# A change to a kernel

A Trainium2 kernel in raw Bass. Each change is traced through the code before it is run; then its result is given, and at the end why.

## The inputs

From the reference program:

~~~python
D_MODEL = 1024
BATCH = 1
SEQ = 256
DEPTH = 2
ATTN_HEADS = 16
HEAD_DIM = 64
ATTN_WIDTH = ATTN_HEADS * HEAD_DIM
IDX_HEADS = 8
IDX_DIM = 64
IDX_SCALE = (IDX_HEADS ** -0.5) * (IDX_DIM ** -0.5)
TOPK_MAX = 256
Q_BLOCK = 128
ROPE_THETA = 10000.0
D_INNER = 2 * D_MODEL
SSM_HEAD_DIM = 64
SSM_HEADS = D_INNER // SSM_HEAD_DIM
SSM_GROUPS = 4
HEADS_PER_GROUP = SSM_HEADS // SSM_GROUPS
D_STATE = 128
SSM_CONV = 4
SSM_CHUNK = 256
XBC_WIDTH = D_INNER + 2 * SSM_GROUPS * D_STATE
D_FF = 2816
FFN_CONV = 3
EPS = 1e-6
SPLITS = (ATTN_WIDTH, ATTN_WIDTH, ATTN_WIDTH, IDX_HEADS * IDX_DIM, IDX_DIM, IDX_HEADS,
          D_INNER, XBC_WIDTH, SSM_HEADS, D_MODEL, D_MODEL)
IN_WIDTH = sum(SPLITS)
SPLIT_POINTS = tuple(int(v) for v in np.cumsum(SPLITS)[:-1])
MLA_HEADS = 8
MLA_NOPE = 64
MLA_ROPE = 32
MLA_QK = MLA_NOPE + MLA_ROPE
MLA_V = 64
MLA_Q_RANK = 384
MLA_KV_RANK = 256
ROPE_BASE = 10000.0
GLA_HEADS = 4
GLA_DK = 64
GLA_DV = 128
GLA_GATE_RANK = 16
GLA_TAU = 16.0
def setup_inputs(seed=0):
    out = dict(first_inputs(seed))
    for name, value in second_inputs(seed + 1).items():
        if name != "x":
            out[name + "_2"] = value
    return out
def setup_inputs(seed=0):
    import zlib
    import numpy as np
    out = dict(_drawn_inputs(seed))
    spreads = {}
    factors = {'q_norm_g': 6.884,
     'k_norm_g': 6.712,
     'ssm_conv_b': 8.0,
     'd_skip': 3.078,
     'ffn_conv_b': 8.0,
     'norm1_g_2': 3.066,
     'mla_q_norm_g_2': 8.0,
     'mla_kv_norm_g_2': 8.0,
     'mla_q_head_g_2': 8.0,
     'mla_k_head_g_2': 8.0,
     'gla_b_gate_2': 3.114,
     'gla_out_g_2': 6.472,
     's5_lam_re_2': 64.0,
     's5_lam_im_2': 24.192,
     's5_b_re_2': 33.864,
     's5_b_im_2': 34.128,
     's5_c_re_2': 34.016,
     's5_c_im_2': 34.672,
     's5_log_dt_2': 25.488,
     's5_b_glu_2': 62.724,
     'gate_b_2': 8.0,
     'norm2_g_2': 4.225}
    for name, (base, spread) in spreads.items():
        noise = np.random.default_rng([zlib.crc32(name.encode()), seed]).standard_normal(out[name].shape)
        drawn = base * np.exp(spread * noise) if base else spread * noise
        out[name] = __import__('jax').numpy.asarray(drawn.astype(out[name].dtype))
    for name, factor in factors.items():
        out[name] = (out[name] * factor).astype(out[name].dtype)
    return out
~~~

## The kernel

This version passes the check below. Parts that the changes do not touch are left out, as marked.

~~~python
from contextlib import ExitStack
import numpy as np
import concourse.bass as bass
from concourse import mybir
F32 = mybir.dt.float32
F32R = mybir.dt.float32r
I32 = mybir.dt.int32
ACT = mybir.ActivationFunctionType
ALU = mybir.AluOpType
T = 256
NEG = -1e30
GONE = -3e38
SLOT = 1024
NSLOT = 5
NHALF = 4
# ... lines 16 to 24 left out
def vec_columns():
    at, n = {}, 0
    for l in range(2):
        for name, k in VECS:
            at[name, l] = n
# ... lines 30 to 36 stand in the diff
    for name, k in CONSTS:
        at[name] = (n, k)
        n += k
    return at, n
def const_array():
# ... lines 42 to 71 left out
    put["invf"][:, 0] = np.tile(inv1, 4)
# ... lines 73 to 80 left out
        self.block, self.parts, self.src, self.mode = block, parts, src, mode
        self.nk = block[3]
        self.n = sum(m for _, m in block[4])
        self.first = self.last = False
class Group:
    def __init__(self, kind, l, gi, units):
        self.kind, self.l, self.gi, self.units = kind, l, gi, units
        self.key = (kind, l, gi)
def split_group(kind, l, gi, name, KC, halves, src, cross=False):
# ... lines 90 to 97 left out
    units = []
# ... lines 99 to 105 left out
def tokens_group(kind, l, gi, name, parts, width):
    units = []
    for k0, nk, segs in parts:
# ... lines 109 to 132 left out
def native_group(kind, l, gi, name, KC, halves, src, mode="native"):
# ... lines 134 to 139 left out
def stage_c(l):
# ... lines 141 to 164 left out
STAGES = [(stage_a, 0), (stage_b, 0), (stage_a, 1), (stage_b, 1), (stage_c, 0), (stage_d, 0), (stage_c, 1),
          (stage_d, 1)]
class Plan:
    def __init__(self):
        self.units, self.groups, self.base, self.stage_of = [], [], [], []
        offset, nsplit, prev = 0, 0, {}
        by_half = {}
        for st, (build, l) in enumerate(STAGES):
# ... lines 173 to 194 left out
        self.opens = set(self.base[:8]) | {g.units[0].i for g in self.groups
                                           if g.kind == "res" and g.gi == 0 and g.stage in (0, 2, 4, 6)}
        self.words = offset
        self.ended = {g.end: g for g in self.groups}
        for st in range(8):
            [g for g in self.groups if g.stage == st][-1].closing = True
        self.closing = [[g for g in self.groups if g.stage == st][-1] for st in range(8)]
        for x in self.units:
# ... lines 203 to 209 stand in the diff
    def inc(self, *key, by=1):
        self.n += by
        if key:
            assert self.counted == (key in self.at) and (not self.counted or self.at[key] == self.n), key
            self.at[key] = self.n
        return self.sem
    def __call__(self, *key):
        return (self.sem, self.at[key]) if self.counted else (self.sem, 1)
    def now(self):
        return self.sem, self.n
class Count:
    def then_inc(self, *a):
        return self
# ... lines 223 to 230 left out
    def wait_ge(self, *events):
        for sem, value in events:
            if self.seen.get(sem.name, 0) < value:
                self.eng.wait_ge(sem, value)
                self.seen[sem.name] = value
# ... lines 236 to 238 left out
        self.P, self.A, self.V, self.G = (sig(f"{name}_{e}") for e in ("tensor", "scalar", "vector", "gpsimd"))
# ... lines 240 to 262 left out
def program(nc, io):
    plan = Plan()
    units = plan.units
    ctx = ExitStack()
    with ctx:
        def sb(name, shape, dt=F32):
            return ctx.enter_context(nc.sbuf_tensor(name, shape, dt))
        def sem(name):
            return ctx.enter_context(nc.semaphore(name))
        sigs = []
        def sig(name):
            sigs.append(Sig(sem(name)))
            return sigs[-1]
        COL, NCOL = vec_columns()
        CON, NCON = const_columns()
        XT = sb("XT", [128, 8, T])
        WH = sb("WH", [128, NHALF, SLOT], F32R)
        WL = sb("WL", [128, NHALF, SLOT], F32R)
        cst = sb("cst", [128, NCON])
        cols = sb("cols", [128, NCOL + 32])
        rows = sb("rows", [128, 128])
        trig = sb("trig", [128, 2, T])
        mod = sb("mod", [128, 2, 48])
        nsc = sb("nsc", [128, 16])
# ... lines 287 to 291 left out
        HTH = sb("HTH", [128, 8, T], F32R)
        HTL = sb("HTL", [128, 8, T], F32R)
        base = int(nc.sbuf_base)
# ... lines 295 to 301 left out
        bank = [ctx.enter_context(nc.psum_tensor(f"bank{i}", [128, 512], F32)) for i in range(8)]
# ... lines 303 to 305 left out
        def col(name, l, i=0, n=1, rows_=128):
            o = COL[name, l] + i
            return cols[0:rows_, o:o + n]
        def ar(off, *dims, p1=128):
            v = AR[0:p1, off:off + int(np.prod(dims))]
            if len(dims) == 2:
                v = v.rearrange("p (a b) -> p a b", b=dims[1])
            elif len(dims) == 3:
                v = v.rearrange("p (a b c) -> p a b c", b=dims[1], c=dims[2])
            return v
# ... lines 316 to 329 left out
        adabuf, silc = ar(oADA, 1024), ar(oSC, 1024)
# ... lines 331 to 344 left out
        SU, U = ar(a2["SU"], 4, T), ar(a2["U"], 16, 64)
# ... lines 346 to 359 left out
        adt2 = small[:, 208:336]
        glr, wgate = small[0:16, 656:912], small[0:16, 912:1168]
        hg, hglu = small[:, 1168:1192], small[:, 1192:1196]
        s5c = lambda i: small[:, 400 + 16 * i:416 + 16 * i]
# ... lines 364 to 370 stand in the diff
        s5_in, wgate_in = sig("s5_in"), sig("wgate_in")
        weights_in = [sig(f"weights_in{i}") for i in range(NSLOT)]
        unit_done = sig("unit_done")
# ... lines 374 to 380 stand in the diff
            return (ev_vector if g.kind in FREED_BY_VECTOR else ev_scalar)(*g.key, g.stage)
        def lo_done(x):
            return (lo_gpsimd if x.pool else lo_vector)(x.i)
        def raw_free(x):
            return lo_done(x) if x.split else unit_done(x.i)
        def raw(x):
            return ring[:, x.i % NSLOT, 0:x.nk * x.n]
        def half(tile, x):
            return tile[:, x.half, 0:x.nk * x.n]
# ... lines 390 to 396 left out
        for st, (build, l) in enumerate(STAGES):
# ... lines 398 to 402 left out
        for l in range(2):
            st = 3 + 2 * l
            for s in S5_TICKS[STAGES[st][0]]:
                agenda.setdefault(plan.base[st] + s, []).append(("s5set", l))
        ada_at = {}
        for n, j in enumerate(range(16, 48)):
            ada_at[plan.base[0] + 1 + 3 * n] = (0, j)
            ada_at[plan.base[2] + 1 + 3 * n] = (1, j)
        for j in range(16):
            ada_at[plan.base[1] + 1 + 4 * j] = (1, j)
        def act_set(x):
# ... lines 414 to 428 stand in the diff
                e.dma_start(dst[:, 2 * gi:2 * gi + 2, :], XT[:, 2 * gi:2 * gi + 2, :]).then_inc(
                    out_done.inc("out", gi, by=16), 16)
            p.wait_ge(out_done("out", 3))
        def tensor_program(e):
# ... lines 433 to 437 left out
            def sums(c, tile, st, start):
                ins = mm(bank[4][:, 0:T], [(con("ones"), tile)], start=start, stop=(c == 7))
                ins.then_inc(sums_done.inc("sum", st, c), 1)
            def boundary(st):
                for c in (range(8) if st == 0 else (6, 7)):
# ... lines 443 to 449 stand in the diff
                mm(L.b[0][:, :], [(con("perm"), flat(IQ[:, 2 * par:2 * par + 2, :]))]).then_inc(L.P.inc("iq", l), 1)
                yield
                if par == 0:
                    p.wait_ge(ev_scalar("ik", l, 0, 2 * l), L.V("iqs", l))
                    mm(L.b[0][:, 0:T], [(con("perm"), IK)]).then_inc(L.P.inc("ik", l), 1)
# ... lines 455 to 466 left out
                for bi in (par, par + 2):
                    yield from rope_pe(L, l, bi, flat(Q[:, 2 * bi:2 * bi + 2, :]), flat(K[:, 2 * bi:2 * bi + 2, :]),
                                       con("blk"), con("perm"), 128)
                    for pr in (2 * bi, 2 * bi + 1):
                        before = pr - 1 if pr % 2 else par * 2 + 1 if bi > 1 else None
# ... lines 472 to 475 left out
            def rope_pe(L, l, bi, xq, xk, ones, perm, n):
                yield
                p.wait_ge(L.A("sq", l, bi))
                mm(L.b[0][0:n, :], [(ones, L.s[0][0:n, :])])
                mm(L.b[1][0:n, :], [(ones, L.s[1][0:n, :])]).then_inc(L.P.inc("ss", l, bi), 1)
# ... lines 481 to 483 left out
                mm(L.b[1][0:n, :], [(perm, xk)]).then_inc(L.P.inc("turn", l, bi), 1)
                yield
            def pair_pe(L, l, pr, before, bi, q, k, v, v_ready):
                p.wait_ge(L.V("k", l, bi))
                if before is not None:
                    p.wait_ge(L.A("o", l, before))
# ... lines 490 to 512 left out
            def ssd(l):
# ... lines 514 to 517 left out
                tri, low, b = con("tri0"), con("tri0", 0, 128), L.b[0]
# ... lines 519 to 521 left out
                mm(b[0:64, 384:512], [(adt2[:, 64:128], low)], start=False).then_inc(L.P.inc("cs", l), 1)
# ... lines 523 to 532 left out
                for g in range(4):
# ... lines 534 to 549 left out
                    ins.then_inc(L.P.inc("xt", l, g), 1)
# ... lines 551 to 566 left out
            def gate(l, g):
# ... lines 568 to 570 left out
                mm(L.b[1][:, 0:T], [(con("ones"), L.s[0][:, T * j:T * j + T]) for j in range(2)]).then_inc(
# ... lines 572 to 728 left out
            SOURCE = {"h": (HTH, HTL), "m": (HTH, HTL), "m2": (HTH, HTL), "o": (OTH, OTL), "y": (XCH, XCL),
# ... lines 730 to 756 left out
            def unit(x):
                g = x.group
                b = bank[g.bank]
                if x.split:
                    wh, wl = chunk3(half(WH, x), x), chunk3(half(WL, x), x)
                    p.wait_ge(lo_done(x))
                else:
                    wn = chunk3(raw(x), x)
                    p.wait_ge(weights_in[x.i % NSLOT](x.i))
                if x.first and g.before:
                    p.wait_ge(bank_free(g.before))
                if x.mode == "split":
                    hi, lo = SOURCE[x.src]
# ... lines 770 to 777 left out
                elif x.mode == "native":
                    src = CQ if x.src == "cq" else CKV
# ... lines 780 to 787 left out
                else:
                    width, k0 = x.mode[1], x.block[2]
                    for t in range(2):
                        tk = slice(128 * t, 128 * t + 128)
                        for k in range(x.nk):
                            p.wait_ge(chunk_ready(x, k0 + k))
                            c = k0 + k
                            pairs = [(HTH[:, c, tk], wh[:, k, :]), (HTL[:, c, tk], wh[:, k, :]),
                                     (HTH[:, c, tk], wl[:, k, :])]
                            ins = mm(b[:, t * width:t * width + x.n], pairs, start=(c + t == 0),
                                     stop=(c == 7 and t == 1))
# ... lines 799 to 811 stand in the diff
                        alone = x is xs[2]
                        mm(o, [(wh[:, k, :], hi[:, k, :]), (wh[:, k, :], lo[:, k, :])], start=(k == 0 and x.first),
                           stop=False)
                        ins = mm(o, [(wl[:, k, :], hi[:, k, :])], start=False,
                                 stop=(k == 7 and (x.last or alone)))
# ... lines 817 to 824 left out
            for u in range(len(units) + 1):
                g = plan.ended.get(u - 3)
                if g and g.kind == "res" and g.gi == 2 and g.stage < 7:
                    p.wait_ge(norm_vector("sq", g.stage + 1, 2))
# ... lines 829 to 844 left out
        def square_tile(c):
            return scr[:, 5 + c // 2 % 2, T * (c % 2):T * (c % 2) + T]
# ... lines 847 to 849 left out
        def residual_ready(st, c):
            l = STAGES[st - 1][1]
            return ev_vector("res", l, c // 2, st - 1) if c % 2 else ev_vector("half", l, c // 2, st - 1)
        def norm_tile(c):
            return scr[:, c // 2, T * (c % 2):T * (c % 2) + T]
        rstd = scr[:, 7, 0:T]
        def scalar_program(e):
            p = Prog(e)
            table = [None, 0]
            def act(out, a, func, bias=None, scale=None, accum=None):
                need = act_set(func)
                if need is not None and need != table[0]:
                    table[0] = need
# ... lines 863 to 869 stand in the diff
                    kw["bias"] = bias
                if scale is not None:
                    kw["scale"] = scale
                if accum is not None:
                    kw["accum_out"] = accum
                return e.activation(out, a, func, **kw)
            def hi(x):
                p.wait_ge(weights_in[x.i % NSLOT](x.i))
                if x.half_before is not None:
                    p.wait_ge(unit_done(x.half_before))
                act(half(WH, x), raw(x), ACT.Copy).then_inc(hi_done.inc(x.i), 1)
            def rsqrt(out, src, n, S, *key, rows_=128):
                act(out, src, ACT.Ln, scale=1.0 / n, bias=con("eps", rows_=rows_)).then_inc(S.inc(), 1)
                p.wait_ge(S.now())
                act(out, out, ACT.Exp, scale=-0.5).then_inc(S.inc(*key), 1)
# ... lines 885 to 899 stand in the diff
                for c in range(8):
                    p.wait_ge(norm_vector("t", st, c))
                    if ab:
                        ins = act(HTH[:, c, :], norm_tile(c), ACT.Identity, bias=mod[:, l, 24 * (st % 2) + c:][:, 0:1])
                    else:
                        ins = act(HTH[:, c, :], norm_tile(c), ACT.Copy)
                    ins.then_inc(norm_scalar.inc("hi", st, c), 1)
            def evac(g, s):
# ... lines 908 to 923 left out
                elif s == 0 and k == "xc":
                    for h in range(2):
                        c = 2 * gi + h
                        act(XC[:, c, :], ps[:, h * T:h * T + T], ACT.Identity, scale=col("ssm_conv_w", l, 72 + c),
                            bias=col("ssm_conv_b", l, c)).then_inc(ev_scalar.inc("conv", l, gi, h), 1)
                elif s == 2 and k == "xc":
                    p.wait_ge(ev_vector("xc", l, gi, st))
                    x = XC[:, 2 * gi:2 * gi + 2, :]
                    act(x, x, ACT.Silu).then_inc(ev_scalar.inc("silu", l, gi), 1)
# ... lines 933 to 935 left out
                elif s == 0 and k == "z":
                    if gi >= 2:
                        p.wait_ge(ev_vector("z", l, gi - 2))
                    act(scr[:, 7 + gi % 2, :], ps[:, :], ACT.Silu).then_inc(ev_scalar.inc(k, l, gi, st), 1)
                elif s == 1 and k == "so":
                    p.wait_ge(ev_vector("mix", l, gi))
                    c = slice(2 * gi, 2 * gi + 2)
                    act(HTH[:, c, :], GA[:, c, :], ACT.Copy).then_inc(ev_scalar.inc("mixhi", l, gi), 1)
                elif s == 1 and k == "res" and gi < 3 and st < 7:
                    p.wait_ge(residual_ready(st + 1, 2 * gi + 1))
                    if gi == 2:
                        p.wait_ge(norm_vector("sq", st + 1, 0))
                    act(scr[:, 5 + gi % 2, :], flat(XT[:, 2 * gi:2 * gi + 2, :]), ACT.Square).then_inc(
                        norm_scalar.inc("sq", st + 1, 2 * gi + 1), 1)
                elif k == "up":
                    t = scr[:, gi % 5, :]
                    if s == 0:
                        if gi >= 5:
                            p.wait_ge(ev_vector("fflo", l, gi - 5))
                        for h, c in enumerate((gi, 22 + gi)):
                            act(t[:, h * T:h * T + T], ps[:, h * T:h * T + T], ACT.Identity,
                                scale=col("ffn_conv_w", l, 88 + c), bias=col("ffn_conv_b", l, c)).then_inc(
                                    ev_scalar.inc("conv2", l, gi, h), 1)
                    elif s == 1:
                        p.wait_ge(ev_vector("up", l, gi, st))
                        act(t[:, T:512], t[:, T:512], ACT.Silu).then_inc(ev_scalar.inc("gated", l, gi), 1)
# ... lines 962 to 972 left out
                elif s == 0 and k == "gr":
                    act(GR[:, 2 * gi:2 * gi + 2, :], v2(ps[:, :]), ACT.Silu).then_inc(ev_scalar.inc(k, l, gi, st), 1)
                elif s == 0 and k in ("q2", "k2"):
                    n, off = (96, a2["QH"]) if k == "q2" else (64, a2["KH"])
                    act(ar(off + 512 * gi, 512, p1=n), ps[0:n, :], ACT.Copy).then_inc(ev_scalar.inc(k, l, gi, st), 1)
                elif s == 0 and k in ("g0", "g1", "g2"):
                    br = int(k[1])
                    p.wait_ge(norm_vector("hg", l))
# ... lines 981 to 984 left out
                    for h in range(2):
                        c = 2 * gi + h
                        ins = act((G2 if br == 2 else GX)[:, c, :], ps[:, h * T:h * T + T], ACT.Tanh, scale=0.5,
                                  bias=hg[:, 8 * br + c:8 * br + c + 1])
                    ins.then_inc(ev_scalar.inc(k, l, gi, st), 1)
                elif s == 1 and k == "b2":
                    p.wait_ge(ev_vector("merge", l, gi))
                    c = slice(2 * gi, 2 * gi + 2)
                    act(HTH[:, c, :], MG[:, c, :], ACT.Copy).then_inc(ev_scalar.inc("mergehi", l, gi), 1)
                elif k == "glu":
                    if s == 0:
                        for h in range(2):
                            c = 2 * gi + h
                            ins = act(scr[:, 7 + gi, h * T:h * T + T], ps[:, h * T:h * T + T], ACT.Tanh, scale=0.5,
                                      bias=hglu[:, c:c + 1])
# ... lines 1000 to 1013 left out
            def rope_act(L, m, bi, xq, xk, n, width, ready):
                p.wait_ge(*ready)
                act(L.s[0][0:n, :], xq, ACT.Square).then_inc(L.A.inc(), 1)
                act(L.s[1][0:n, :], xk, ACT.Square).then_inc(L.A.inc("sq", m, bi), 1)
                yield
                p.wait_ge(L.P("ss", m, bi))
                for i in range(2):
                    act(L.s[i][0:n, :], L.b[i][0:n, :], ACT.Ln, scale=1.0 / width,
                        bias=con("eps", rows_=n)).then_inc(L.A.inc(), 1)
                p.wait_ge(L.A.now())
                for i in range(2):
                    ins = act(L.s[i][0:n, :], L.s[i][0:n, :], ACT.Exp, scale=-0.5)
                ins.then_inc(L.A.inc("rs", m, bi), 1)
# ... lines 1027 to 1067 left out
            def ssd(l):
# ... lines 1069 to 1081 left out
                for g in range(4):
                    yield
                    yield
                    for j in range(4):
# ... lines 1086 to 1089 left out
                        for hh in range(2):
                            h, o, s = 2 * c + hh, hh * T, L.s[hh]
                            act(s[:, 0:T], L.b[0][:, o:o + T], ACT.Relu, scale=-1.0, bias=ncs[:, h:h + 1])
                            ins = act(s[:, T:384], L.b[0][:, o + 128:o + T], ACT.Relu, scale=-1.0,
                                      bias=ncs[:, 32 + h:33 + h])
# ... lines 1095 to 1126 left out
            def gla(l):
                L, st = LA, 4 + 2 * l
                p.wait_ge(L.P("gate", l))
                for c in range(2):
                    act(L.s[0][:, c * T:c * T + T], L.b[0][:, c * T:c * T + T], ACT.Identity,
                        bias=col("gla_b_gate_2", l, c)).then_inc(L.A.inc(), 1)
# ... lines 1133 to 1167 left out
            def norms(l):
                L = LB
                for X, n, key in ((CQ, 3, "cq"), (CKV, 2, "ckv")):
# ... lines 1171 to 1176 left out
                    ins.then_inc(L.A.inc(key + "sq", l), 1)
# ... lines 1178 to 1196 left out
            def s5set(l):
                L = LC
                step, r, th, tm, cs, sn, cr, ci, u1, re = (s5c(i) for i in range(10))
                p.wait_ge(in_cols("in"), h_ready(3 + 2 * l, 7))
                act(step, col("s5_log_dt_2", l, 0, 16), ACT.Exp).then_inc(L.A.inc("step", l), 1)
# ... lines 1202 to 1207 left out
                p.wait_ge(L.V("half", l))
# ... lines 1209 to 1212 left out
            def s5(l):
# ... lines 1214 to 1245 left out
                p.wait_ge(L.A.now())
# ... lines 1247 to 1290 left out
                    act(BRH[2][:, c, :], SU[:, c, :], ACT.Copy, scale=0.5).then_inc(L.A.inc("yshi", l, j), 1)
                yield
                yield
            make = {"attn0": lambda l: attn(l, LA, 0), "attn1": lambda l: attn(l, LB, 1), "ssd": ssd,
                    "gate0": lambda l: gate(l, 0), "gate1": lambda l: gate(l, 1), "gate2": lambda l: gate(l, 2),
# ... lines 1296 to 1309 stand in the diff
            act(y, x, ACT.Abs).then_inc(start_scalar.inc("abs"), 1)
            p.wait_ge(start_vector("half"))
            act(trig[:, 0, :], y, ACT.Sin).then_inc(start_scalar.inc("trig"), 1)
# ... lines 1313 to 1324 stand in the diff
                    evac(g, 0)
                    evac(g, 1)
                if u + 3 < len(units) and units[u + 3].split:
                    hi(units[u + 3])
                for s in range(3):
                    g = plan.ended.get(u - 1 - s)
# ... lines 1331 to 1337 left out
        def vector_program(e):
            p = Prog(e)
            def serial(ins, S, *key):
                ins.then_inc(S.inc(*key), 1)
                p.wait_ge(S.now())
            def lo(x):
                p.wait_ge(hi_done(x.i))
                e.tensor_tensor(half(WL, x), raw(x), half(WH, x).bitcast(F32), ALU.subtract).then_inc(
                    lo_vector.inc(x.i), 1)
            def residual(g, l):
                st, ps = g.stage, bank[g.bank]
                p.wait_ge(unit_done(g.end))
                if st < 4:
                    p.wait_ge(ada_vec("part", l, 1 + st % 2))
                for h in range(2):
                    c = 2 * g.gi + h
                    x, y = XT[:, c, :], ps[:, h * T:h * T + T]
                    if st in (0, 2):
                        ins = e.scalar_tensor_tensor(x, y, hgain[:, c:c + 1], x, ALU.mult, ALU.add)
                    elif st in (1, 3):
                        ins = e.scalar_tensor_tensor(x, y, mod[:, l, 40 + c:41 + c], x, ALU.mult, ALU.add)
                    elif st in (4, 6):
                        ins = e.scalar_tensor_tensor(x, y, 0.5, x, ALU.mult, ALU.add)
                    else:
# ... lines 1362 to 1374 stand in the diff
                def low(c):
                    p.wait_ge(norm_scalar("hi", st, c))
                    h = HTH[:, c, :].bitcast(F32)
                    if st < 4:
                        ins = e.scalar_tensor_tensor(HTL[:, c, :], norm_tile(c), mod[:, l, 24 * (st % 2) + c:][:, 0:1],
                                                     h, ALU.add, ALU.subtract)
                    else:
                        ins = e.tensor_tensor(HTL[:, c, :], norm_tile(c), h, ALU.subtract)
                    ins.then_inc(norm_vector.inc("lo", st, c), 1)
                for c in range(8):
# ... lines 1385 to 1388 left out
                    e.scalar_tensor_tensor(norm_tile(c), XT[:, c, :], gain, rstd, ALU.mult, ALU.mult).then_inc(
# ... lines 1390 to 1394 left out
                if st in (4, 6):
                    e.tensor_scalar(hg, col("gate_b_2", l, 0, 24), 0.5, None, ALU.mult).then_inc(norm_vector.inc(), 1)
                    e.tensor_scalar(hglu, col("s5_b_glu_2", l, 0, 4), 0.5, None, ALU.mult).then_inc(
                        norm_vector.inc("hg", l), 1)
            def conv(name, ntap, l, cs, outs, ps, ready, g):
                nch = 24 if name == "ssm_conv" else 44
                at = list(ready)
                for d in range(1, ntap):
                    for h in range(2):
# ... lines 1404 to 1407 left out
                        if d == ntap - 1 and h:
                            ins.then_inc(ev_vector.inc(*g.key, g.stage), 1)
# ... lines 1410 to 1412 left out
            def evac(g, s):
# ... lines 1414 to 1418 left out
                if s == 0 and k == "dt":
                    src = v2(ps[:, 0:128])
                    p.wait_ge(in_rows("in"))
                    e.tensor_copy(v2(small[:, 64:80]), src[:, :, 0:8])
                    e.tensor_tensor(v2(dt), src[:, :, 8:40], twice(rows[:, 32 * l:32 * l + 32]), ALU.add).then_inc(
# ... lines 1424 to 1442 left out
                elif s == 1 and k == "so":
                    p.wait_ge(ev_scalar("mixhi", l, gi))
                    e.tensor_tensor(HTL[:, c2, :], GA[:, c2, :], HTH[:, c2, :].bitcast(F32), ALU.subtract).then_inc(
# ... lines 1446 to 1448 left out
                elif s == 1 and k == "res" and st < 7:
                    p.wait_ge(norm_scalar("sq", st + 1, 2 * gi + 1))
# ... lines 1451 to 1453 left out
                    else:
                        p.wait_ge(norm_vector("sq", st + 1, gi - 1))
                        serial(e.tensor_tensor(square_sum, square_sum, t[:, 0:T], ALU.add), norm_vector)
                        ins = e.tensor_tensor(square_sum, square_sum, t[:, T:512], ALU.add)
                    ins.then_inc(norm_vector.inc("sq", st + 1, gi), 1)
                elif k == "up":
# ... lines 1460 to 1467 left out
                    else:
                        p.wait_ge(ev_scalar("ffhi", l, gi))
                        e.tensor_tensor(FFP[0][1][:, gi, :], vv, FFP[0][0][:, gi, :].bitcast(F32),
                                        ALU.subtract).then_inc(ev_vector.inc("fflo", l, gi), 1)
# ... lines 1472 to 1484 left out
                elif s == 1 and k == "b2":
                    p.wait_ge(ev_scalar("mergehi", l, gi))
                    e.tensor_tensor(HTL[:, c2, :], MG[:, c2, :], HTH[:, c2, :].bitcast(F32), ALU.subtract).then_inc(
                        ev_vector.inc("mergelo", l, gi), 1)
                elif k == "glu":
# ... lines 1490 to 1493 left out
                    elif s == 1:
                        p.wait_ge(ev_scalar("gluhi", l, gi))
                        e.scalar_tensor_tensor(GOL[:, c2, :], GO[:, c2, :], 0.25, GOH[:, c2, :].bitcast(F32),
                                               ALU.mult, ALU.subtract).then_inc(ev_vector.inc("glulo", l, gi), 1)
                elif k == "ff":
# ... lines 1499 to 1502 left out
                    elif s == 1:
                        p.wait_ge(ev_scalar("ff2hi", l, gi))
                        e.tensor_tensor(FFP[1][1][:, c2, :], v2(t), FFP[1][0][:, c2, :].bitcast(F32),
                                        ALU.subtract).then_inc(ev_vector.inc("ff2lo", l, gi), 1)
# ... lines 1507 to 1555 left out
            def attn(l, L, par):
# ... lines 1557 to 1595 left out
                before = None
                for bi in (par, par + 2):
                    yield from rope_dve(L, l, bi, flat(Q[:, 2 * bi:2 * bi + 2, :]), flat(K[:, 2 * bi:2 * bi + 2, :]),
                                        col("q_norm_g", l), col("k_norm_g", l), cosa, sina, 128)
                    for pr in (2 * bi, 2 * bi + 1):
                        yield from pair_dve(L, l, pr, before, lambda t: MS[:, 0:128] if t == 0 else MS[:, 128:384],
                                            0.125, 16 * par, [LA.V("mask", l), LB.V("mask", l), L.V("k", l, bi)])
                        before = pr
# ... lines 1604 to 1638 left out
                    e.tensor_tensor(cb[:, 0:128], b[:, 0:128], con("tri0", 0, 128), ALU.mult)
                    e.tensor_copy(cb[:, 128:256], b[:, 128:256])
                    e.tensor_tensor(cb[:, 256:384], b[:, 256:384], con("tri0", 0, 128), ALU.mult).then_inc(
                        L.V.inc("cb", l, g), 1)
# ... lines 1643 to 1689 left out
            def gla(l):
# ... lines 1691 to 1726 left out
                S = [s[:, 0:256], s[:, 256:512], s2[:, 0:256]]
# ... lines 1728 to 1809 left out
                e.tensor_scalar(tm, tm, -1.0, float(np.pi / 2), ALU.mult, ALU.add).then_inc(V.inc("half", l), 1)
# ... lines 1811 to 1882 left out
            def s5(l):
# ... lines 1884 to 1886 left out
                def steps(r):
                    p.wait_ge(ev_scalar("su", l, 0, 4 + 2 * l), ev_scalar("su", l, 1, 4 + 2 * l), L.G("bs", l))
                    src = SU[32 * r:32 * r + 32, :, :].rearrange("p c (k i) -> p c k i", i=4)
# ... lines 1890 to 1900 left out
                    serial(e.tensor_tensor(own, con("id")[96:128, 96:128].unsqueeze(1).to_broadcast([32, 16, 32]),
                                           dd[96:128, :].unsqueeze(2).to_broadcast([32, 16, 32]), ALU.mult), V)
# ... lines 1903 to 1905 left out
                def back_turn(h):
# ... lines 1907 to 1912 left out
                    p.wait_ge(V.now())
                    serial(e.tensor_tensor(a1, g_im, table(0, h), ALU.mult), V)
                    e.tensor_tensor(a1, a1, a2_, ALU.subtract).then_inc(V.inc("turned", l, h), 1)
                def scans(h):
                    a0, a1, a2_, a3 = S5_TILES[h]
                    for out, src in ((a2_, a0), (a0, a1)):
                        p.wait_ge(V.now())
# ... lines 1920 to 1924 left out
                def turn(h):
                    a0, a1, a2_, a3 = S5_TILES[h]
                    p.wait_ge(V.now())
                    e.tensor_tensor(a1, a2_, table(0, h), ALU.mult).then_inc(V.inc(), 1)
                    serial(e.tensor_tensor(a3, a0, table(1, h), ALU.mult), V)
                    e.tensor_tensor(a1, a1, a3, ALU.subtract).then_inc(V.inc(), 1)
# ... lines 1931 to 1982 left out
                for j in range(2):
                    c = slice(2 * j, 2 * j + 2)
                    p.wait_ge(L.A("yshi", l, j))
                    e.scalar_tensor_tensor(BRL[2][:, c, :], SU[:, c, :], 0.5, BRH[2][:, c, :].bitcast(F32), ALU.mult,
                                           ALU.subtract).then_inc(V.inc("yslo", l, j), 1)
                yield
            def ada(l, j, tile, ready):
                p.wait_ge(ready, start_scalar("c"))
                e.tensor_tensor_reduce(tile, tile, silc, 1.0, 0.0, ALU.mult, ALU.add, mod[:, l, j:j + 1]).then_inc(
                    ada_vec.inc("sum", l, j), 1)
                part = {15: 0, 23: 1, 47: 2}.get(j)
                if part is not None:
                    a, b = ((0, 16), (16, 24), (24, 48))[part]
                    p.wait_ge(in_cols("in"), ada_vec.now())
                    serial(e.tensor_tensor(mod[:, l, a:b], mod[:, l, a:b], col("b_ada", l, a, b - a), ALU.add), ada_vec)
                    if part == 1:
                        ins = e.tensor_scalar(hgain, mod[:, l, 16:24], 0.5, None, ALU.mult)
                    else:
                        ins = e.scalar_tensor_tensor(nsc[:, 4 * part:4 * part + 8], mod[:, l, a + 8:a + 16], 1.0,
                                                     col("norm2_g" if part else "norm1_g", l, 0, 8), ALU.add, ALU.mult)
                    ins.then_inc(ada_vec.inc("part", l, part), 1)
            make = {"attn0": lambda l: attn(l, LA, 0), "attn1": lambda l: attn(l, LB, 1), "ssd": ssd,
                    "gate0": lambda l: gate(l, 0), "gate1": lambda l: gate(l, 1), "gate2": lambda l: gate(l, 2),
                    "gate3": lambda l: gate(l, 3), "cuto": cuto, "gla": gla, "norms": norms,
                    "heads0": lambda l: heads(l, 0), "heads1": lambda l: heads(l, 1), "cutm": cutm, "s5": s5,
                    "s5set": s5set}
# ... lines 2009 to 2029 stand in the diff
                    evac(g, 0)
                    evac(g, 1)
                for v in (() if u in plan.opens else (u + 2, u + 3) if u + 1 in plan.opens else (u + 2,)):
                    if v < len(units) and units[v].split and not units[v].pool:
                        lo(units[v])
                for s in range(3):
                    g = plan.ended.get(u - 1 - s)
# ... lines 2037 to 2046 left out
        def gpsimd_program(e):
            p = Prog(e)
            S = LC.G
            def powers(l, i):
                p.wait_ge(LC.V("lam", l), S.now())
                re, im = (BS[:, c, :, 16 * i + 16:16 * i + 32] for c in range(2))
                a, b = (s5c(n).unsqueeze(2).to_broadcast([128, 16, 16]) for n in (10, 11))
                m0, m1 = (trig[:, n, :].rearrange("p (a b) -> p a b", b=16) for n in range(2))
                m2, m3 = (ar(a2["U"] + 512 + 256 * n, 16, 16) for n in range(2))
                for m, x, y in ((m0, re, a), (m1, im, b), (m2, re, b), (m3, im, a)):
                    e.tensor_tensor(m, x, y, ALU.mult).then_inc(S.inc(), 1)
                p.wait_ge(S.now())
# ... lines 2059 to 2071 stand in the diff
                    else:
                        p.wait_ge(start_scalar("c"))
                    before = ada_at[u]
                    e.dma_start(adabuf, io["wada"][before[0], before[1]]).then_inc(ada_in.inc(*before, by=16), 16)
                for l in range(2):
                    at = u - plan.base[3 + 2 * l]
                    if at == 2:
                        p.wait_ge(h_ready(3 + 2 * l, 7))
                        e.dma_start(ar(a2["C0"], 512), io["s5"][l, 0]).then_inc(s5_in.inc(by=16), 16)
                        e.dma_start(ar(a2["U"], 512), io["s5"][l, 1]).then_inc(s5_in.inc(l, by=16), 16)
                        e.dma_start(wgate, io["wgate"][l]).then_inc(wgate_in.inc(l, by=16), 16)
                    if at == 10:
                        p.wait_ge(s5_in(l))
                        e.tensor_copy(BS[:, :, :, 48:64], ar(a2["U"], 2, 16, 16)).then_inc(S.inc(), 1)
# ... lines 2086 to 2088 left out
                    if at == 0:
                        p.wait_ge(h_ready(4 + 2 * l, 7))
                        e.memset(ar(a2["QH"], 2048), 0.0).then_inc(S.inc(), 1)
                        e.memset(ar(a2["KH"], 2048), 0.0).then_inc(S.inc(), 1)
                        e.memset(ar(a2["VV"], 2048), 0.0).then_inc(S.inc("zero", l), 1)
# ... lines 2094 to 2100 left out
                    if at == 12:
                        p.wait_ge(LC.P("in", l, 1))
                        e.memset(ar(a2["BS"], 2048), 0.0).then_inc(S.inc("padc", l), 1)
        posi = scr[:, 8, 0:T].bitcast(I32)
# ... lines 2105 to 2138 left out
def lay_out(x, blocks):
    at, n = vec_columns()
    cols = np.zeros((128, n), np.float32)
# ... lines 2142 to 2149 left out
    for name, l, k0, nk, segs in blocks:
# ... lines 2151 to 2171 left out
def declare(nc):
# ... lines 2173 to 2175 left out
    io = {k: nc.dram_tensor("in_" + k, s, I32 if k == "pos" else F32, kind="ExternalInput").ap()
          for k, s in shapes.items()}
    io["out"] = nc.dram_tensor("out_0", [128, 2048], F32, kind="ExternalOutput").ap()
# ... lines 2179 to 2189 left out
~~~

## The check

Each version is built for the chip and then run in the instruction-level simulator with its race detector on. The run must end, and the outputs must be finite and agree with the reference within bounds. A version can fail by a data race, a semaphore race, a deadlock, NaN or inf, wrong values, a read of memory that it has not written, or a refusal by the build. The simulator fills memory that was never written with NaN and refuses most reads of bytes that still belong to an earlier tile. The race detector takes semaphore waits and drains, with what follows from them, as order. Queue order serves between TensorE's matmuls and transposes, except in the row-tile case below; on another engine it does not order a compute instruction's write after an earlier compute instruction's read, whatever the distance. It also counts as data races, when nothing orders them, two engines on one PSUM bank and 32-partition quadrant, reads included; two matmuls from different row tiles of one tiling mode into one bank and quadrant; and two Pool instructions in which different Q7 cores both read or both write the same 16 partitions, the cores being counted from each operand's start partition. A wait on an engine's compute instruction covers its earlier compute instructions. Most reads of SBUF or PSUM bytes last written under another tensor's name are refused, padding included.

## Change 1, to the kernel above

~~~diff
--- before.py
+++ after.py
@@ -30,7 +30,7 @@
             n += k
     at["c", 0] = n
     return at, n + 8
-CONSTS = [("id", 128), ("ones", 128), ("blk", 128), ("perm", 128), ("perm2", 128), ("tri0", 256),
+CONSTS = [("ones", 128), ("id", 128), ("blk", 128), ("perm", 128), ("perm2", 128), ("tri0", 256),
           ("mask", 256), ("cos2", 256), ("sin2", 256), ("scan", 256), ("invf", 1), ("eps", 1), ("same", 32)]
 def const_columns():
     at, n = {}, 0
@@ -203,7 +203,7 @@
             b = self.base[x.stage + 1] - self.base[x.stage]
             u = x.i - self.base[x.stage]
             x.pool = x.split and (STAGES[x.stage][0] is stage_b and u < 44 and x.i % 4 == 3
-                                  or STAGES[x.stage][0] is stage_c and 15 <= u < 45 and u % 3 == 0)
+                                  or STAGES[x.stage][0] is stage_c and 15 <= u < 45 and u % 3 == 0 or x.i < 3)
 class Sig:
     def __init__(self, sem):
         self.sem, self.at, self.n, self.counted = sem, {}, 0, False
@@ -364,7 +364,7 @@
         LA, LB = Lane(sig, "lane_a", bank[2:4], [scr[:, 0, :], scr[:, 1, :]]), Lane(
             sig, "lane_b", bank[4:6], [scr[:, 2, :], scr[:, 3, :]])
         LC = Lane(sig, "lane_c", bank[6:8], [scr[:, 4, :], scr[:, 5, :], scr[:, 6, :]])
-        in_cols, in_cst, in_xt, in_pos, in_rows, in_c = (sig("in_" + x) for x in ("cols", "cst", "xt", "pos", "rows",
+        in_cols, in_cst, in_tail, in_xt, in_pos, in_rows, in_c = (sig("in_" + x) for x in ("cols", "cst", "tail", "xt", "pos", "rows",
                                                                                  "c"))
         ada_first = [sig(f"in_ada{j}") for j in range(16)]
         ada_in, ada_vec = sig("ada_in"), sig("ada_vector")
@@ -374,7 +374,7 @@
         hi_done, lo_vector, lo_gpsimd = sig("hi_done"), sig("lo_vector"), sig("lo_gpsimd")
         ev_scalar, ev_vector = sig("bank_scalar"), sig("bank_vector")
         sums_done, norm_scalar, norm_vector = sig("sums_done"), sig("norm_scalar"), sig("norm_vector")
-        start_scalar, start_vector = sig("start_scalar"), sig("start_vector")
+        start_scalar, start_vector, start_gpsimd = sig("start_scalar"), sig("start_vector"), sig("start_gpsimd")
         out_done = sig("out_done")
         FREED_BY_VECTOR = {"dt", "xc", "ao", "so", "res", "up", "pe", "b0", "b1", "b2"}
         def bank_free(g):
@@ -414,15 +414,19 @@
             return 6 if x in (ACT.Ln, ACT.Exp, None) else 18 if x in (ACT.Silu, ACT.Tanh, ACT.Sin) else None
         def sync_program(e):
             p = Prog(e)
-            e.dma_start(cst[:, :], io["cst"]).then_inc(in_cst.inc("in", by=16), 16)
             e.dma_start(XT[:, :, :], io["xt"].rearrange("p (a b) -> p a b", b=T)).then_inc(in_xt.inc("in", by=16), 16)
-            for j in range(0, 16, 2):
+            def load(x):
+                src = io["w"][x.offset:x.offset + 128 * x.nk * x.n].rearrange("(p f) -> p f", p=128)
+                e.dma_start(raw(x), src).then_inc(weights_in[x.i % NSLOT].inc(x.i, by=16), 16)
+            for j in range(8):
                 e.dma_start(ar(1024 * j, 1024), io["wada"][0, j]).then_inc(ada_first[j].inc("in", by=16), 16)
-            for x in units:
+                if j < 3:
+                    load(units[j])
+            p.wait_ge(ada_first[13]("in"))
+            for x in units[3:]:
                 if x.i >= NSLOT:
                     p.wait_ge(raw_free(units[x.i - NSLOT]))
-                src = io["w"][x.offset:x.offset + 128 * x.nk * x.n].rearrange("(p f) -> p f", p=128)
-                e.dma_start(raw(x), src).then_inc(weights_in[x.i % NSLOT].inc(x.i, by=16), 16)
+                load(x)
             dst = io["out"].rearrange("p (a b) -> p a b", b=T)
             for gi in range(4):
                 p.wait_ge(ev_vector("res", 1, gi, 7))
@@ -443,7 +447,7 @@
                     p.wait_ge(norm_scalar("sq", st, c))
                     if c == 0:
                         p.wait_ge(in_cst("in"))
-                    sums(c, square_tile(c), st, start=(c == 0))
+                    sums(c, square_tile(c) if st else norm_tile(c), st, start=(c == 0))
             def attn(l, L, par):
                 kw, c0 = 128 * (par + 1), 128 * par
                 p.wait_ge(ev_scalar("iq", l, par, 2 * l))
@@ -799,13 +803,13 @@
                 ins.then_inc(unit_done.inc(x.i), 1)
             def opening(xs):
                 hi, lo = SOURCE[xs[0].src]
-                for x in xs:
-                    p.wait_ge(lo_done(x))
-                    if x.first and x.group.before:
-                        p.wait_ge(bank_free(x.group.before))
                 for k in range(8):
                     p.wait_ge(chunk_ready(xs[0], k))
                     for x in xs:
+                        if k == 0:
+                            p.wait_ge(lo_done(x))
+                            if x.first and x.group.before:
+                                p.wait_ge(bank_free(x.group.before))
                         h, at, m = x.parts[0]
                         wh, wl = chunk3(half(WH, x), x), chunk3(half(WL, x), x)
                         o = bank[x.group.bank][0:m, h * T:h * T + T]
@@ -863,7 +867,7 @@
                     table[1] += 1
                     e.add_instruction(mybir.InstLoadActFuncSet(name=f"I-{4000000 + table[1]}", act_func_set_id=need,
                                                                ins=[], outs=[]))
-                if func is None:
+                if out is None:
                     return None
                 kw = {}
                 if bias is not None:
@@ -885,15 +889,10 @@
             def boundary(st):
                 l, ab = STAGES[st][1], st < 4
                 act(None, None, None)
-                if st == 0:
-                    p.wait_ge(in_xt("in"))
-                for c in (range(8) if st == 0 else (6, 7)):
-                    if st:
-                        p.wait_ge(residual_ready(st, c))
-                    if c >= 4:
-                        p.wait_ge(sums_done("sum", st, c - 4) if st == 0 else norm_vector("sq", st, 1))
+                for c in (6, 7):
+                    p.wait_ge(residual_ready(st, c), norm_vector("sq", st, 1))
                     act(square_tile(c), XT[:, c, :], ACT.Square).then_inc(norm_scalar.inc("sq", st, c), 1)
-                p.wait_ge(sums_done("sum", st, 7), in_cst("in"))
+                p.wait_ge(sums_done("sum", st, 7))
                 rsqrt(rstd, bank[4][:, 0:T], 1024, norm_scalar, "rs", st)
                 if ab:
                     p.wait_ge(ada_vec("part", l, 2 * (st % 2)))
@@ -1296,14 +1295,17 @@
                     "gate3": lambda l: gate(l, 3), "cuto": cuto, "gla": gla, "norms": norms,
                     "heads0": lambda l: heads(l, 0), "heads1": lambda l: heads(l, 1), "cutm": cutm, "s5": s5,
                     "s5set": s5set}
-            e.dma_start(cols[:, 0:NCOL], io["cols"]).then_inc(in_cols.inc("in", by=16), 16)
-            e.dma_start(posi, io["pos"].partition_broadcast(128)).then_inc(in_pos.inc("in", by=16), 16)
             e.dma_start(silc, io["crow"].partition_broadcast(128)).then_inc(in_c.inc("in", by=16), 16)
-            for j in range(1, 16, 2):
+            for j in range(8, 16):
+                if j == 9:
+                    e.dma_start(cols[:, 0:NCOL], io["cols"]).then_inc(in_cols.inc("in", by=16), 16)
                 e.dma_start(ar(1024 * j, 1024), io["wada"][0, j]).then_inc(ada_first[j].inc("in", by=16), 16)
-            e.dma_start(rows[:, :], io["rows"].partition_broadcast(128)).then_inc(in_rows.inc("in", by=16), 16)
+            act(None, None, ACT.Silu)
             p.wait_ge(in_c("in"))
             act(silc, silc, ACT.Silu).then_inc(start_scalar.inc("c"), 1)
+            p.wait_ge(in_xt("in"))
+            for c in range(8):
+                act(norm_tile(c), XT[:, c, :], ACT.Square).then_inc(norm_scalar.inc("sq", 0, c), 1)
             x, y = scr[:, 4, 0:T], scr[:, 4, T:512]
             p.wait_ge(start_vector("angle"))
             act(trig[:, 1, :], x, ACT.Sin).then_inc(start_scalar.inc(), 1)
@@ -1313,12 +1315,18 @@
             p.wait_ge(in_cst("in"))
             for r in (slice(0, 32), slice(32, 64)):
                 act(picks[r, :], con("id")[r, r], ACT.Copy).then_inc(start_scalar.inc(*(("pick",) if r.start else ())), 1)
+            act(None, None, None)
+            p.wait_ge(sums_done("sum", 0, 7))
+            rsqrt(rstd, bank[4][:, 0:T], 1024, norm_scalar, "rs", 0)
+            for c in range(8):
+                if c % 2 == 0 and c < 6:
+                    hi(units[c // 2])
+                p.wait_ge(start_gpsimd("t", c))
+                act(HTH[:, c, :], norm_tile(c), ACT.Identity, bias=mod[:, 0, c:c + 1]).then_inc(
+                    norm_scalar.inc("hi", 0, c), 1)
             live = {}
             for u in range(len(units) + 1):
-                if u == 0:
-                    for x in units[0:3]:
-                        hi(x)
-                if u < len(units) and u in plan.base:
+                if u and u < len(units) and u in plan.base:
                     boundary(plan.base.index(u))
                 g = plan.ended.get(u - 1)
                 if g and urgent(g):
@@ -1362,13 +1370,10 @@
                         ins = e.tensor_tensor(x, y, x, ALU.add)
                     ins.then_inc(ev_vector.inc("res" if h else "half", l, g.gi, st), 1)
             def boundary(st):
-                if st:
-                    residual(plan.closing[st - 1], STAGES[st - 1][1])
+                residual(plan.closing[st - 1], STAGES[st - 1][1])
                 if st == 8:
                     return
                 l = STAGES[st][1]
-                if st == 0:
-                    p.wait_ge(in_xt("in"), in_cols("in"))
                 if st < 4:
                     p.wait_ge(ada_vec("part", l, 2 * (st % 2)))
                 p.wait_ge(norm_scalar("rs", st))
@@ -2009,21 +2014,40 @@
             e.memset(picks[64:128, :].bitcast(F32), 0.0)
             e.memset(csr[64:128, :].bitcast(F32), 0.0).then_inc(start_vector.inc("zero"), 1)
             x, y = scr[:, 4, 0:T], scr[:, 5, 0:T]
-            p.wait_ge(in_pos("in"), in_cst("in"))
+            p.wait_ge(in_pos("in"), in_tail("in"))
             serial(e.tensor_copy(x, posi), start_vector)
             serial(e.tensor_scalar(x, x, con("invf"), None, ALU.mult), start_vector)
             reduce_angle(x, y, start_vector, "angle")
             p.wait_ge(start_scalar("abs"))
             y = scr[:, 4, T:512]
             e.tensor_scalar(y, y, -1.0, float(np.pi / 2), ALU.mult, ALU.add).then_inc(start_vector.inc("half"), 1)
-            for j in range(16):
-                ada(0, j, ar(1024 * j, 1024), ada_first[j]("in"))
+            def low(c):
+                p.wait_ge(norm_scalar("hi", 0, c))
+                e.scalar_tensor_tensor(HTL[:, c, :], norm_tile(c), mod[:, 0, c:c + 1], HTH[:, c, :].bitcast(F32), ALU.add,
+                                       ALU.subtract).then_inc(norm_vector.inc("lo", 0, c), 1)
+            p.wait_ge(start_scalar("c"))
+            for n in range(4):
+                for j in (2 * n, 2 * n + 8, 2 * n + 1, 2 * n + 9):
+                    tile = ar(1024 * j, 1024)
+                    p.wait_ge(ada_first[j]("in"))
+                    e.tensor_tensor_reduce(tile, tile, silc, 1.0, 0.0, ALU.mult, ALU.add, mod[:, 0, j:j + 1]).then_inc(
+                        ada_vec.inc("sum", 0, j), 1)
+                if n:
+                    low(2 * n - 2)
+                    low(2 * n - 1)
+                p.wait_ge(in_cols("in"), ada_vec.now())
+                for j in (2 * n, 2 * n + 8):
+                    two = mod[:, 0, j:j + 2]
+                    ins = e.tensor_tensor(two, two, col("b_ada", 0, j, 2), ALU.add)
+                    ins.then_inc(ada_vec.inc(), 1)
+                p.wait_ge(ada_vec.now())
+                e.scalar_tensor_tensor(nsc[:, 2 * n:2 * n + 2], two, 1.0, col("norm1_g", 0, 2 * n, 2), ALU.add,
+                                       ALU.mult).then_inc(ada_vec.inc("pair", n), 1)
+            low(6)
+            low(7)
             live = {}
             for u in range(len(units) + 1):
-                if u == 0:
-                    for x in units[0:3]:
-                        lo(x)
-                if u in plan.base:
+                if u and u in plan.base:
                     boundary(plan.base.index(u))
                 g = plan.ended.get(u - 1)
                 if g and urgent(g):
@@ -2059,13 +2083,28 @@
                 e.tensor_tensor(BS[:, 0, :, 16 * i:16 * i + 16], m0, m1, ALU.subtract).then_inc(S.inc(), 1)
                 e.tensor_tensor(BS[:, 1, :, 16 * i:16 * i + 16], m2, m3, ALU.add).then_inc(
                     S.inc(*(("bs", l) if i == 0 else ())), 1)
+            def lo(x):
+                p.wait_ge(hi_done(x.i))
+                e.tensor_tensor(half(WL, x), raw(x), half(WH, x).bitcast(F32), ALU.subtract).then_inc(
+                    lo_gpsimd.inc(x.i), 1)
+            tail = CON["invf"][0]
+            e.dma_start(posi, io["pos"].partition_broadcast(128)).then_inc(in_pos.inc("in", by=16), 16)
+            e.dma_start(cst[:, tail:NCON], io["cst"][:, tail:NCON]).then_inc(in_tail.inc("in", by=16), 16)
+            e.dma_start(cst[:, 0:tail], io["cst"][:, 0:tail]).then_inc(in_cst.inc("in", by=16), 16)
+            e.dma_start(rows[:, :], io["rows"].partition_broadcast(128)).then_inc(in_rows.inc("in", by=16), 16)
+            p.wait_ge(norm_scalar("rs", 0))
+            for c in range(8):
+                p.wait_ge(ada_vec("pair", c // 2))
+                e.tensor_tensor(norm_tile(c), XT[:, c, :], nsc[:, c:c + 1].to_broadcast([128, T]), ALU.mult).then_inc(
+                    start_gpsimd.inc(), 1)
+                p.wait_ge(start_gpsimd.now())
+                e.tensor_tensor(norm_tile(c), norm_tile(c), rstd, ALU.mult).then_inc(start_gpsimd.inc("t", c), 1)
+                if c % 2 and c < 6:
+                    lo(units[c // 2])
             before = None
             for u in range(len(units)):
                 if u + 3 < len(units) and units[u + 3].pool:
-                    x = units[u + 3]
-                    p.wait_ge(hi_done(x.i))
-                    e.tensor_tensor(half(WL, x), raw(x), half(WH, x).bitcast(F32), ALU.subtract).then_inc(
-                        lo_gpsimd.inc(x.i), 1)
+                    lo(units[u + 3])
                 if u in ada_at:
                     if before:
                         p.wait_ge(ada_vec("sum", *before))
~~~

### Trace

1. Diff, in order.
 - CONSTS: "ones" and "id" swap columns in `cst`.
 - Plan: units 0 to 2 become `pool`.
 - New semaphores `in_tail` and `start_gpsimd`.
 - Sync: the `cst` load goes. XT, ada tiles 0 to 7 and units 0 to 2 are loaded first, then a wait on `ada_first[13]`, then the rest.
 - PE: stage 0 sums read `norm_tile(c)` (scr 0 to 3). `opening` takes its waits at k == 0.
 - Scalar: `act` tests `out`; boundary(0) moves into the start code, with squares into scr 0 to 3, `rsqrt`, eight HTH writes and three `hi`.
 - Vector: boundary(0) is replaced by an ada loop in four pairs, with `low(c)`.
 - Gpsimd: loads pos, tail, cst and rows; makes the norm products; does `lo` for units 0 to 2.

2. Constants. `const_columns` makes offsets by name, and the printed line of `const_array` fills `put["invf"]` by name. The swap keeps both widths at 128, so "blk" still starts at 256. The lines that fill `put` are left out. `tail = CON["invf"][0]` splits the columns into 0:tail and tail:NCON, which together cover `cst` with no gap.

3. Who waits for each part of `cst`? "invf" is read by VectorE after `in_tail`. "eps" lies in the tail too, while ScalarE waits only on `in_cst`. Does `rsqrt` read "eps" unordered? Earlier in its stream ScalarE does `p.wait_ge(start_vector("angle"))`, and VectorE increments that after waiting on `in_tail`, so the order follows. "ones" on PE: `p.wait_ge(in_cst("in"))` at c == 0. "id" for `picks`: ScalarE waits on `in_cst`. VectorE no longer waits on `in_cst` itself, but `low(c)` waits on `norm_scalar("hi", 0, c)`, issued after that scalar wait. Every consumer is covered.

4. Squares. ScalarE waits `in_xt`, then writes scr[:, c//2, T*(c%2)] for c = 0..7, which is slots 0 to 3. The angle work uses slots 4 and 5, posi slot 8, rstd slot 7; none meets them. `norm_scalar` goes 1..8 for "sq", 9 and 10 for `rsqrt` ("rs"), 11..18 for "hi". PE reads tile c after "sq" c. GpSimd overwrites the tiles after "rs", which follows `sums_done("sum", 0, 7)`, so PE's reads are over. The body of `reduce_angle` is left out; it is given x and y in slots 4 and 5.

5. GpSimd products. `XT[:, c, :] * nsc[:, c:c+1].to_broadcast([128, T])`: SBUF operands only, fp32, and the Trainium skill's GPSIMD page bars PSUM alone. XT has landed, since "rs" follows the scalar wait on `in_xt`. nsc column c follows `ada_vec("pair", c // 2)`. The second product reads the first after `start_gpsimd.now()`. Counts: c = 0 gives 1 and 2, c = 3 gives 7 and 8, c = 7 gives 15 and 16. All operands start at partition 0, so each core stays on its own partitions.

6. The ada loop. n = 0 takes j = 0, 8, 1, 9; n = 3 takes 6, 14, 7, 15. All sixteen are covered. Is `two` the right slice after the inner loop? It is mod[:, 0, 2n+8:2n+10], the scale half, as the old `mod[:, l, a + 8:a + 16]` was. The shift half 2n:2n+2 also received its bias. Both adds follow `ada_vec.now()`, and the nsc write waits again. The "pair" value is above both adds' increments, so the scalar bias `mod[:, 0, c:c + 1]`, reached through `start_gpsimd("t", c)`, is final. Values equal the former ones.

7. Lost keys. `ada_vec("part", 0, 0)`, `norm_vector("t", 0, c)` and `lo_vector` for units 0 to 2 are no longer incremented. Their printed waiters are the boundary functions, now entered only with u nonzero, and `lo_done`, which selects `lo_gpsimd` by `x.pool`. `norm_vector("lo", 0, c)` keeps its key. `h_ready` and `chunk_ready` are left out; nothing printed asks them for a missing key.

8. Deadlock among three engines?
 - Vector at n = 1 does `low(0)`, `low(1)` before "pair" 1: these need "hi" 0 and 1, hence "t" 0 and 1, hence "pair" 0 and "rs". "rs" needs "angle", "half" and PE's sums, all earlier than the ada loop or independent of it.
 - GpSimd after c = 1 does `lo(0)`, needing `hi(0)`, issued before scalar waits for t 0. `lo(1)` after c = 3 needs `hi(1)`, issued after "t" 1. `lo(2)` after c = 5 needs `hi(2)`, issued after "t" 3.
 - Vector at n = 3 needs "hi" 4 and 5, hence "t" 4 and 5, which need only "pair" 2.
 - Sync waits `ada_first[13]`, loaded from the scalar queue with no wait in front. Units 0 to 2 are issued before that wait, and unit 3 is wanted only later.
 Each wait points backwards; no cycle.

9. Pool units. GpSimd's main loop starts at `units[u + 3]`, unit 3, so units 0 to 2 are split once. Vector: u = 0 is in `opens` and gives (), u = 1 gives unit 3. `raw_free` for unit 5 waits on `lo_gpsimd` of unit 0, so the ring slot is not reloaded early. WL and WH slots of the first units have no earlier user.

10. Reuse after the start. nsc[0:8] is rewritten by `ada(1, 15)`: VectorE has waited for "hi" 7, which follows "t" 7, so GpSimd's reads are over. rstd (scr 7) is rewritten by ScalarE's z evacuation, after scalar's own wait on "t" 7. scr 0 to 3 are read by `low`, and PE's chunks follow "lo". The ada tiles in AR: a first evacuation needs a finished group, hence chunk 7, hence "pair" 3, hence every reduction. HTH and HTL are tensors of their own, allocated before `base`. XT's residual write comes after all of this.

11. `opening`. Each x waits for `lo_done` and its bank before its own first matmul at k = 0; later k need nothing new. Does this admit a write into a busy bank? No: the wait stands directly before that unit's first write. Start and stop flags are untouched, and waiting later on PE only frees it sooner.

12. `act`: `act(None, None, ACT.Silu)` emits table 18 and returns at `out is None`; Square, Copy and Identity ask for no set; `act(None, None, None)` gives set 6 before Ln. `posi` is a closure name defined before the functions run. Pos moves with its own dtype, so the GpSimd queue does no cast.

13. Weighing. The riskiest new access is GpSimd's in-place product on `norm_tile(c)` with XT, nsc and rstd. It closes by `p.wait_ge(norm_scalar("rs", 0))` with `p.wait_ge(ada_vec("pair", c // 2))`. What remains is in omitted lines only: a hidden waiter on a dropped key, or a scratch slot inside `reduce_angle`. The forecast is that the version passes.

Verdict before the run: it passes the check (chance of passing: 82 in 100).

### Result

The version passed the check.

## Why change 1 passed

A near version was refused by the build:

~~~text
ValueError: I-28490: Engine Pool is invalid for TensorScalarPtr instruction. Must be DVE. A scalar_tensor_tensor runs only on the Vector engine (DVE), and the compiler refuses the program. Use nc.vector.scalar_tensor_tensor
  line 2222, in kernel: blocks = program(nc, declare(nc))
  line 2159, in program: @block.gpsimd
  line 2161, in _: gpsimd_program(eng)
  line 2098, in gpsimd_program: e.scalar_tensor_tensor(norm_tile(c), XT[:, c, :], nsc[:, c:c + 1], rstd, ALU.mult, ALU.mult).then_inc(
~~~

From that version to this one:

~~~diff
--- before.py
+++ after.py
@@ -365,5 +365,5 @@
             sig, "lane_b", bank[4:6], [scr[:, 2, :], scr[:, 3, :]])
         LC = Lane(sig, "lane_c", bank[6:8], [scr[:, 4, :], scr[:, 5, :], scr[:, 6, :]])
-        in_cols, in_cst, in_xt, in_pos, in_rows, in_c = (sig("in_" + x) for x in ("cols", "cst", "xt", "pos", "rows",
+        in_cols, in_cst, in_tail, in_xt, in_pos, in_rows, in_c = (sig("in_" + x) for x in ("cols", "cst", "tail", "xt", "pos", "rows",
                                                                                  "c"))
         ada_first = [sig(f"in_ada{j}") for j in range(16)]
@@ -2015,5 +2015,5 @@
             e.memset(csr[64:128, :].bitcast(F32), 0.0).then_inc(start_vector.inc("zero"), 1)
             x, y = scr[:, 4, 0:T], scr[:, 5, 0:T]
-            p.wait_ge(in_pos("in"), in_cst("tail"))
+            p.wait_ge(in_pos("in"), in_tail("in"))
             serial(e.tensor_copy(x, posi), start_vector)
             serial(e.tensor_scalar(x, x, con("invf"), None, ALU.mult), start_vector)
@@ -2090,5 +2090,5 @@
             tail = CON["invf"][0]
             e.dma_start(posi, io["pos"].partition_broadcast(128)).then_inc(in_pos.inc("in", by=16), 16)
-            e.dma_start(cst[:, tail:NCON], io["cst"][:, tail:NCON]).then_inc(in_cst.inc("tail", by=16), 16)
+            e.dma_start(cst[:, tail:NCON], io["cst"][:, tail:NCON]).then_inc(in_tail.inc("in", by=16), 16)
             e.dma_start(cst[:, 0:tail], io["cst"][:, 0:tail]).then_inc(in_cst.inc("in", by=16), 16)
             e.dma_start(rows[:, :], io["rows"].partition_broadcast(128)).then_inc(in_rows.inc("in", by=16), 16)
@@ -2096,6 +2096,8 @@
             for c in range(8):
                 p.wait_ge(ada_vec("pair", c // 2))
-                e.scalar_tensor_tensor(norm_tile(c), XT[:, c, :], nsc[:, c:c + 1], rstd, ALU.mult, ALU.mult).then_inc(
-                    start_gpsimd.inc("t", c), 1)
+                e.tensor_tensor(norm_tile(c), XT[:, c, :], nsc[:, c:c + 1].to_broadcast([128, T]), ALU.mult).then_inc(
+                    start_gpsimd.inc(), 1)
+                p.wait_ge(start_gpsimd.now())
+                e.tensor_tensor(norm_tile(c), norm_tile(c), rstd, ALU.mult).then_inc(start_gpsimd.inc("t", c), 1)
                 if c % 2 and c < 6:
                     lo(units[c // 2])
~~~

The easiest place to break is the norm product moved to GpSimd. The near version wrote it as `e.scalar_tensor_tensor(norm_tile(c), XT[:, c, :], nsc[:, c:c + 1], rstd, ...)` in `gpsimd_program`, and the build refused it: "Engine Pool is invalid for TensorScalarPtr instruction. Must be DVE". That engine rule comes from the message. The refusal came at build, so that version has no run.

This version uses two `e.tensor_tensor` multiplies. The first reads `nsc[:, c:c + 1].to_broadcast([128, T])`, so the gain is an ordinary tensor operand and no pointer scalar remains. All operands are fp32 and lie in SBUF; the skill's GPSIMD page bars PSUM.

The split adds a read of `norm_tile(c)` after its write on the same engine. `p.wait_ge(start_gpsimd.now())` stands between them, and only the second multiply carries the key `"t", c`. The counts are 1 and 2 for c = 0, and 15 and 16 for c = 7. ScalarE's Identity therefore waits for the finished product.

The other inputs are ordered by `p.wait_ge(norm_scalar("rs", 0))`, which covers `rstd`, XT and the end of PE's reads of the squares, and by `p.wait_ge(ada_vec("pair", c // 2))`, which covers nsc.

On a chip. No chip run of this version is shown, and a pass in the simulator leaves that open.

The trace in hindsight. The forecast was right. Step 5 decided it, on the ordering side. Its words "bars PSUM alone" are false: the GPSIMD page also has the compiler back end reject the exact integer add on 64-bit tiles, and the message shows Pool barred from `scalar_tensor_tensor`. The trace never weighed which instruction forms Pool accepts. Step 8's "which need only "pair" 2" is false: GpSimd reaches c = 4 after `lo(units[0])` and `lo(units[1])`, so `t` 4 and 5 also need `hi` of units 0 and 1, besides `rs`. Both stand earlier in ScalarE's order, so no cycle arises.

Steps 2, 4, 7 and 10 rested partly on left-out lines: the constant fill, `reduce_angle`, `h_ready` and `chunk_ready`. The pass settles those doubts for the simulator only.

To carry over. When elementwise work moves from VectorE to GpSimd, check that Pool accepts each instruction form, not only that operands are in SBUF; if one instruction is split in two, check for a wait between them and that the ready key sits on the second.
